# A change to a kernel

A Trainium2 kernel in raw Bass. Each change is traced through the code before it is run; then its result is given, and at the end why.

## The inputs

From the reference program:

~~~python
D_MODEL = 1024
BATCH = 1
SEQ = 256
DEPTH = 2
CTX_LEN = 256
GRID_W = 64
Q_BLOCK = 128
ROPE_BASE = 10000.0
NORM_EPS = 1e-6
MLA_HEADS = 8
MLA_NOPE = 64
MLA_ROPE = 32
MLA_V = 64
Q_LORA = 256
KV_LORA = 128
MLA_WIDTH = MLA_HEADS * MLA_V
CONV_CH = 512
CONV_WIDTH = 31
DIFF_HEADS = 4
DIFF_HD = 64
DIFF_WIDTH = DIFF_HEADS * 2 * DIFF_HD
N_BRANCH = 3
IN_SPLITS = (Q_LORA, KV_LORA, MLA_ROPE, 2 * CONV_CH, DIFF_WIDTH, DIFF_WIDTH, DIFF_WIDTH, N_BRANCH * D_MODEL)
IN_COLS = Q_LORA + KV_LORA + MLA_ROPE + 2 * CONV_CH + 3 * DIFF_WIDTH + N_BRANCH * D_MODEL
N_GROUPS = 4
EXPERTS_PER_GROUP = 8
N_EXPERTS = N_GROUPS * EXPERTS_PER_GROUP
TOP_K_IN_GROUP = 2
EXPERT_FF = 256
kernel_name = 'hybrid_mla_conformer_diffattn_hmoe_block'
~~~

The reference program's inputs, by name, type and shape:

~~~text
x: float32 [1, 256, 1024]
c: float32 [1, 1024]
ctx: float32 [1, 256, 1024]
c_ctx: float32 [1024]
w_ada: float32 [2, 1024, 6144]
b_ada: float32 [2, 6144]
norm1_g: float32 [2, 1024]
w_in: float32 [2, 1024, 6048]
q_norm_g: float32 [2, 256]
w_uq: float32 [2, 256, 768]
kv_norm_g: float32 [2, 128]
w_ukv: float32 [2, 128, 1024]
conv_w: float32 [2, 31, 512]
conv_b: float32 [2, 512]
conv_ln_g: float32 [2, 512]
conv_ln_b: float32 [2, 512]
lam_q1: float32 [2, 64]
lam_k1: float32 [2, 64]
lam_q2: float32 [2, 64]
lam_k2: float32 [2, 64]
diff_subln_g: float32 [2, 128]
w_o_mla: float32 [2, 512, 1024]
w_o_conv: float32 [2, 512, 1024]
w_o_diff: float32 [2, 512, 1024]
w_out: float32 [2, 1024, 1024]
norm2_g: float32 [2, 1024]
w_rg: float32 [2, 1024, 4]
b_rg: float32 [2, 4]
w_re: float32 [2, 1024, 32]
b_re: float32 [2, 32]
w_gate: float32 [2, 32, 1024, 256]
w_up: float32 [2, 32, 1024, 256]
w_down: float32 [2, 32, 256, 1024]
final_g: float32 [1024]
~~~

## The kernel

This version passes the check below. Parts that the changes do not touch are left out, as marked.

~~~python
import math
from contextlib import ExitStack
import numpy as np
import concourse.bass as bass
from concourse import mybir
D = 1024
KD = D // 128
SEQ, CTX = 256, 256
T = CTX + SEQ
DEPTH = 2
GRID_W = 64
ROPE_BASE = 10000.0
# ... lines 13 to 15 left out
CC, CW = 512, 31
HD, DH = 4, 64
NG, EG, FF = 4, 8, 256
NE = NG * EG
CT = CC // 128
# ... lines 21 to 24 left out
NRING = 3
NADA = 12
OVER = 15
NSLOT = 6
OVER_AT = 12
NB = (NE + 1, NE)
# ... lines 31 to 54 left out
def build(nc, a):
    f32, i32 = mybir.dt.float32, mybir.dt.int32
    ALU, ACT, AX = mybir.AluOpType, mybir.ActivationFunctionType, mybir.AxisListType
    MUL, ADD, SUB = ALU.mult, ALU.add, ALU.subtract
# ... lines 59 to 61 left out
    def sem(name):
        return ctx.enter_context(nc.semaphore(name))
    def grid(ap, n):
        return ap.rearrange("p (n m) -> p n m", n=n)
    with ctx:
# ... lines 67 to 85 left out
        yt = [arena[:, 16384 + T * c:16384 + T * c + T] for c in range(4)] + [yt_more[:, c] for c in range(3)] + [arena[:, 43760:44272]]
        outw = [grid(arena[:, 4096 * n:4096 * n + 4096], KD) for n in range(2)]
# ... lines 88 to 97 left out
        st = sb("st", [128, 16])
# ... lines 99 to 105 left out
        yg = grid(arena[:, 0:8192], 8)
# ... lines 107 to 144 left out
        full = {"a": sem("act_tile_full"), "d": sem("dve_tile_full")}
        empty = {"a": sem("act_tile_empty"), "d": sem("dve_tile_empty")}
        number = {"a": {}, "d": {}}
        ring_ready = [sem(f"ring_ready{s}") for s in range(NRING)]
        unit_end = {}
        loaded = sem("inputs_loaded")
        cvec_loaded, ident_loaded, vec_loaded = sem("cvec_loaded"), sem("ident_loaded"), sem("vec_loaded")
        x_loaded = [sem(f"x_loaded{t}") for t in range(4)]
        router_loaded, fing_loaded = sem("router_loaded"), sem("fing_loaded")
        hid_half = sem("hid_half")
        gu_ready = [sem(f"gu_ready{j}") for j in range(NSLOT)]
        wd_ready = [sem(f"wd_ready{j}") for j in range(NSLOT)]
        passed = sem("waits_passed")
        lam_sums, lam_exps = sem("lam_sums"), sem("lam_exps")
        consts_set = sem("consts_set")
        silc_tanh, silc_ready = sem("silc_tanh"), sem("silc_ready")
        dve_step, pool_step = sem("dve_step"), sem("pool_step")
        out_ready, out_stored = sem("out_ready"), sem("out_stored")
        NAMES = ["scaled", "sq_ready", "ms_ready", "rs_ready", "xn_a", "xn_d", "shifted_a", "shifted_d", "stat_ready", "recip_ready",
                 "conv_v", "conv_sq", "conv_scaled", "conv_act", "conv_out",
                 "rope_part", "rope_pool", "kr_ready", "pool_set", "scores", "scores_max", "exp_ready",
                 "probs_ready", "pt_full", "pt_ready", "pv_full", "attn_out", "merge_part", "yt_ready", "g1_ready",
# ... lines 167 to 177 stand in the diff
            return n + l * LAYER0[name]
        def dprob(u):
            return P[:, 2 * (u % 2):2 * (u % 2) + 2, :]
# ... lines 181 to 193 left out
        def merge_done(l, r0, r1):
            done = []
            for r_ in range(r0, r1):
# ... lines 197 to 201 left out
                for at, unit_, after in ((GATES // 2, "mg", 0), (GATES, "mg", 1), (ALL, "mo", 0)):
                    if r == at - 1:
                        done.append(("ada", 0, (f"mg{2 * b + after}" if unit_ == "mg" else f"mo{b}", l, 0)))
                    if (r_ - KD) % ALL == at - 1 and r_ >= KD:
# ... lines 206 to 211 stand in the diff
            eng.wait_ge(sm, value)
            eng.sem_inc(passed, 1)
        def con_at(n):
# ... lines 215 to 249 left out
        def _(pe):
# ... lines 251 to 253 left out
            def begin(b, name):
                n = len(number[b]) + 1
                made["a"], made["d"] = int(b == "a"), int(b == "d")
                assert (name not in number[b])
                number[b][name] = n
                bank = pools[b][n % len(pools[b])]
                if bank in newest:
                    pe.wait_ge(empty[b], newest[bank])
                newest[bank] = n
                bank_of[name] = PS[bank]
                return PS[bank]
# ... lines 265 to 267 left out
            def end(b, ins):
                ins.then_inc(full[b], 1)
# ... lines 270 to 273 left out
            def mm(out, w, rhs, start, stop):
                return nc.tensor.matmul(out, w, rhs, start=start, stop=stop)
# ... lines 276 to 301 left out
            def column_tile(b, name, w, q0, cols=128, kk=KD, src=None, shifted=False):
                ps = begin(b, name)
                for k in range(kk):
                    if shifted:
                        pe.wait_ge(S[0]["shifted_a" if k < 4 else "shifted_d"], 2 * (k % 4 + 1))
# ... lines 307 to 314 left out
            def turn_x(l, kind, q, t, src=None):
                s = S[l]
                src = xn[:, t % 2, :] if src is None else src
                for half, ready in ((0, "xn_a"), (1, "xn_d")):
                    pe.wait_ge(s[ready], q + 1)
                    ps = begin("ad"[half], (kind, l, t, half))
                    for k in range(4):
                        last = nc.tensor.transpose(ps[:, 128 * k:128 * k + 128],
                                                   src[:, 512 * half + 128 * k:512 * half + 128 * k + 128], ident)
                    end("ad"[half], last)
# ... lines 325 to 347 left out
            for l in range(DEPTH):
                s = S[l]
                q0 = 0 if l == 0 else CTX
                qt0 = q0 // 128
                if l == 1:
                    for q, t in enumerate((2, 3)):
                        turn_x(1, "n1", q, t)
                    for b, half in (("a", 0), ("d", 1)):
                        pe.wait_ge(empty[b], number[b][("n1", 1, 3, half)])
                def glu_tiles(j):
                    w = unit(("glu", l, j))[:, 0:4096].rearrange("p (k n m) -> p k n m", k=KD, n=4)
                    for i in range(2):
                        column_tile("a", ("gluG", l, 2 * j + i), lambda k: w[:, k, 2 * i + 1, :], q0, 128, KD, h,
                                    shifted=l == 0 and i == j == 0)
# ... lines 362 to 371 left out
                for i, (c0, cols, qq) in enumerate(((0, 128, q0), (128, 128, q0), (256, 128, 0))):
                    if l == 1 and i == 2:
                        for b, half in (("a", 0), ("d", 1)):
                            pe.wait_ge(empty[b], number[b][("n1", 1, 1, half)])
# ... lines 376 to 421 left out
                for t in range(4):
                    ps = begin("a", ("dv", l, t))
                    for k in range(KD):
                        last = mm(ps[:, :], h[:, k, t * 128:t * 128 + 128], w[:, k, :], k == 0, k == KD - 1)
                    end("a", last)
# ... lines 427 to 431 left out
                def conv_norm(u):
                    if u == 0:
                        pe.wait_ge(s["conv_v"], seen(l, "conv_v", 1))
                        sums(("lnM", l), [cv[:, c, q0:T] for c in range(CT)], "d")
                    elif u == 5:
                        pe.wait_ge(s["conv_sq"], CT)
                        sums(("lnV", l), [lora[:, c, q0:T] for c in range(CT)])
                def gate_step(b, c, k):
                    if c % 4 == 0 and k == 0:
                        unit((f"mg{2 * b + c // 4}", l, 0))
                    if k == 0:
                        begin("a", ("gate", l, c, b))
                    w = ring[:, unit_no[(f"mg{2 * b + c // 4}", l, 0)] % NRING, :].rearrange("p (c k m) -> p c k m", c=4, k=KD)
                    ins = mm(bank_of[("gate", l, c, b)][:, 0:T - q0], w[:, c % 4, k, :], h[:, k, q0:T], k == 0, k == KD - 1)
                    if k == KD - 1:
                        end("a", ins)
                        if c % 4 == 3:
                            used((f"mg{2 * b + c // 4}", l, 0), "a")
                def branch_step(b, c, k):
                    if c == 0 and k == 0:
                        unit((f"mo{b}", l, 0))
                        if b == 0:
                            pe.wait_ge(s["conv_out"], CT)
# ... lines 455 to 480 left out
                pe.wait_ge(s["rope_pool"], seen(l, "rope_pool", 3))
                pe.wait_ge(s["pool_set"], seen(l, "pool_set", 2))
# ... lines 483 to 568 left out
                TT = 4 - qt0
                NX = 4
                C = (T - q0) // 8
# ... lines 572 to 588 stand in the diff
                        last = mm(ps[:, 0:NG + NE], h[:, k, 128 * t:128 * t + 128], wr[:, k, :], k == 0, k == KD - 1)
                    end("d", last)
                    for half in range(2):
                        ps = begin("a", ("back", l, t, half))
                        for k in range(4):
                            last = nc.tensor.transpose(ps[:, 128 * k:128 * k + 128],
                                                       h[:, 4 * half + k, 128 * t:128 * t + 128], ident)
                        end("a", last)
                def rank_tile(j):
                    pe.wait_ge(s["mask_ready"], seen(l, "mask_ready", j + 1))
                    for t in range(j, TT + 1):
                        last = mm(PS[7][:, t * 32:t * 32 + 32], ones[:, :] if j < t else rcon_at("tri"), big[4][:, j, :],
                                  j == t == 0, (j, t) == (TT - 1, TT))
# ... lines 602 to 619 stand in the diff
                    spread_rows(l, "g2", ada[l], 5 * KD, TOK)
                def slots(name, ready, n):
                    ps = begin("d", (name, l))
                    pe.wait_ge(s["place_ready"], seen(l, "place_ready", ready))
                    for m in range(2):
                        for t in range(TT):
                            first, final = (m, t) == (0, 0), (m, t) == (1, TT - 1)
                            if n == NE:
                                for g in range(GS):
                                    last = mm(ps[C * g:C * g + C, 0:NE // GS], place[l][:, m, t, 0:C], what[l][:, m, t, g:n:GS], first, final)
# ... lines 630 to 646 left out
                def gather_turn(g):
                    pe.wait_ge(s[f"xg_ready{g % 2}"], 16 * (g // 2 + 1))
                    if g:
                        pe.wait_ge(s["xgt_ready"], GS * g)
                    r = 128 if g < NE // GS else C
                    for k in range(KD):
# ... lines 653 to 661 stand in the diff
                    last.then_inc(full_sem, 1)
                def hidden_turn(par, full_sem):
                    for k in range(2):
                        last = nc.tensor.transpose(PS[0][:, k * C:k * C + C], hid[0:C, par, k * 128:k * 128 + 128],
                                                   ident[0:C, 0:C])
                    last.then_inc(full_sem, 1)
                def down_products(par, slot, full_sem):
                    w = grid(slot, 2)
                    for k in range(2):
                        for n in range(2):
                            last = mm(PS[6 + par][64 * n:64 * n + C, :], hidt[:, par, k * C:k * C + C],
                                      w[:, k, n * 512:n * 512 + 512], k == 0, k == 1)
# ... lines 674 to 684 stand in the diff
                        pe.wait_ge(s["hidt_ready"], e)
                    hidden_turn(e % 2, s["ht_full"])
                def do_down(e):
                    pe.wait_ge(wd_ready[e % NSLOT], 16 * loads_of_slot(l, e))
                    pe.wait_ge(s["hidt_ready"], e + 1)
                    if e >= 2:
                        pe.wait_ge(s["y_act"], e - 1)
                    down_products(e % 2, wd[e % NSLOT], s["y_full"])
                gather_turn(0)
                for e in range(NB[l]):
# ... lines 695 to 707 left out
                with pe.If(nx > X0):
                    pe.wait_ge(s["y_act"], NB[l])
# ... lines 710 to 727 left out
                pe.wait_ge(s["y_act"], NB[l])
# ... lines 729 to 732 left out
        def _(act):
# ... lines 734 to 749 left out
            def row_root(s, q, t):
                c, r = q % 2, 4 + q % 2
                f(xn[:, t % 2, :], x[:, t, :], ACT.Square, accum_out=st[:, c:c + 1]).then_inc(s["sq_ready"], 1)
                act.wait_ge(s["sq_ready"], q + 1)
                f(st[:, r:r + 1], st[:, c:c + 1], ACT.Sqrt, scale=1.0 / D, bias=eps).then_inc(s["ms_ready"], 1)
            def row_norm(s, q, t):
                row_root(s, q, t)
                act.wait_ge(s["rs_ready"], q + 1)
                f(xn[:, t % 2, 0:512], x[:, t, 0:512], ACT.Copy, scale=st[:, 4 + q % 2:5 + q % 2]).then_inc(s["xn_a"], 1)
            def shifted(l, kind, which, t):
                ps = take((kind, l, t, 0))
                v = 1 if t < 2 else 0
                for k in range(4):
                    ins = f(h[:, k, 128 * t:128 * t + 128], ps[:, 128 * k:128 * k + 128], ACT.Identity,
                            scale=mod[l][:, which * KD + k, v:v + 1], bias=ada[l][:, 3 * KD * which + k, v:v + 1])
                give(ins)
# ... lines 766 to 774 left out
            for t in range(4):
                act.wait_ge(x_loaded[t], 16)
                f(xs[:, t, :], x[:, t, :], ACT.Square, accum_out=st[:, t:t + 1]).then_inc(S[0]["sq_ready"], 1)
            act.wait_ge(S[0]["sq_ready"], 4)
            f(st[:, 4:8], st[:, 0:4], ACT.Sqrt, scale=1.0 / D, bias=eps).then_inc(S[0]["ms_ready"], 4)
            act.wait_ge(S[0]["rs_ready"], 4)
            for t in range(4):
                f(xs[:, t, 0:512], x[:, t, 0:512], ACT.Copy, scale=st[:, 4 + t:5 + t]).then_inc(S[0]["xn_a"], 1)
# ... lines 783 to 793 left out
            for l in range(DEPTH):
                s = S[l]
                q0 = 0 if l == 0 else CTX
                qt0, NQ = q0 // 128, T - q0
# ... lines 798 to 808 left out
                else:
                    for q, t in enumerate((2, 3, 0, 1)):
                        act.wait_ge(S[0]["resid"], 8 + q + 1)
# ... lines 812 to 851 left out
                act.wait_ge(empty["d"], Dn[("gluA", l, CT - 1)])
# ... lines 853 to 878 left out
                def conv_norm(u):
                    if u == 2:
                        act.wait_ge(empty["d"], Dn[("lnM", l)])
                        for c in range(CT):
                            f(lora[:, c, q0:T], cv[:, c, q0:T], ACT.Square).then_inc(s["conv_sq"], 1)
                    elif u == 5:
                        ps = take(("lnV", l))
                        give(f(lora[:, 3, q0:T], ps[:, 0:NQ], ACT.Sqrt, scale=1.0 / CC, bias=eps))
                    elif u == 9:
                        for c in range(CT):
                            act.wait_ge(s["conv_scaled"], c + 1)
                            f(cv[:, c, q0:T], cv[:, c, q0:T], ACT.Identity, scale=0.5,
                              bias=vec_at(l, "ln_b")[:, c:c + 1]).then_inc(s["conv_act"], 1)
                            act.wait_ge(s["conv_act"], 2 * c + 1)
                            f(lora[:, c, q0:T], cv[:, c, q0:T], ACT.Tanh).then_inc(s["conv_act"], 1)
                AU, DU = attn_units(l)
# ... lines 895 to 919 left out
                def gate(b, c):
# ... lines 921 to 923 left out
                    if b == 0 and c == KD - 1:
                        act.wait_ge(s["conv_out"], CT)
                    if b == 2:
                        act.wait_ge(s["merge_part"], seen(l, "merge_part", c + 1))
# ... lines 928 to 963 left out
                def h2_store(t):
                    for half in range(2):
                        ps = take(("back", l, t, half))
                        if t - qt0 >= 2:
                            act.wait_ge(s[f"h2_stored{t % 2}"], seen(l, f"h2_stored{t % 2}", 16))
                        give(f(h2t[:, t % 2, 512 * half:512 * half + 512], ps[:, :], ACT.Copy))
                    act.wait_ge(empty["a"], A[("back", l, t, 1)])
                    act.dma_start(h2d[l][(t - qt0) * 128:(t - qt0) * 128 + 128, :], h2t[:, t % 2, :]).then_inc(s[f"h2_stored{t % 2}"], 16)
# ... lines 972 to 981 stand in the diff
                    act.wait_ge(s["xn_d"], 4)
                    for half in range(2):
                        r = slice(64 * half, 64 * half + 64)
                        ps = take(("g2", l, 0, half))
# ... lines 986 to 989 left out
                C = NQ // 8
                GS = 128 // C
                def xgt_copy(e):
                    act.wait_ge(s["xgt_full"], e // GS + 1)
                    if e >= 2:
                        act.wait_ge(s["gu_full"], e - 1)
# ... lines 996 to 999 left out
                def gate_tanh(e):
                    act.wait_ge(s["gu_full"], e + 1)
# ... lines 1002 to 1004 left out
                def y_out(e):
                    p = e % 2
                    act.wait_ge(s["y_full"], e + 1)
                    if e >= 2:
                        act.wait_ge(s[f"y_stored{p}"], 16 * (e // 2))
                    f(yy[0:64 + C, p, :], PS[6 + p][0:64 + C, :], ACT.Copy).then_inc(s["y_act"], 1)
# ... lines 1011 to 1022 left out
                with act.If(nx > X0):
                    act.wait_ge(s["y_stored0"], 16 * ((NB[l] + 1) // 2))
# ... lines 1025 to 1041 left out
            for q, t in ((6, 2), (7, 3)):
                act.wait_ge(S[1]["resid"], 4 + q - 5)
                row_root(S[1], q, t)
        @block.vector
        def _(dve):
# ... lines 1047 to 1049 left out
            def step(ins):
                own[0] += 1
                ins.then_inc(dve_step, 1)
                dve.wait_ge(dve_step, own[0])
# ... lines 1054 to 1068 left out
            def scales(l, which):
                dve.wait_ge(empty["d"], max(Dn[("adaT", l, u)] for u in {0: (0, 1, 2, 3), 1: (8, 9), 2: (4, 5)}[which]))
                if which == 2:
                    V.tensor_scalar(mod[l][:, 16:24, :], ada[l][:, 16:24, :], 0.5, None, MUL).then_inc(S[l]["g1_ready"], 1)
                    dve.wait_ge(S[l]["g1_ready"], seen(l, "g1_ready", 1))
# ... lines 1074 to 1076 left out
                ins = stt(mod[l][:, which * KD:which * KD + KD, :], ada[l][:, c0:c0 + KD, :], 1.0, g, ADD, MUL)
                if which == 0:
                    ins.then_inc(S[l]["scaled"], 1)
                else:
                    step(ins)
            def row_rstd(s, q):
                dve.wait_ge(s["ms_ready"], q + 1)
                r = st[:, 4 + q % 2:5 + q % 2]
                V.reciprocal(r, r).then_inc(s["rs_ready"], 1)
# ... lines 1086 to 1092 stand in the diff
                dve.wait_ge(S[l]["scaled"], seen(l, "scaled", 1))
                v = 1 if t < 2 else 0
                for k in range(4, KD):
# ... lines 1096 to 1111 stand in the diff
            V.memset(ones[:, :], 1.0).then_inc(consts_set, 1)
            step(V.memset(silz, 0.0))
            step(V.memset(small[:, :], 0.0))
            V.memset(small[:, 0:1], EPS).then_inc(consts_set, 1)
            dve.wait_ge(silc_tanh, 1)
            step(stt(silc[:, 0:16], silc[:, 0:16], 1.0, silc[:, 16:32], ADD, MUL))
            V.tensor_scalar(silz.rearrange("p (k n) -> p k n", k=KD)[:, :, 0:2], silc[:, 0:16].rearrange("p (k n) -> p k n", k=KD),
                            0.5, None, MUL).then_inc(silc_ready, 1)
            dve.wait_ge(S[0]["ms_ready"], 4)
            V.reciprocal(st[:, 4:8], st[:, 4:8]).then_inc(S[0]["rs_ready"], 4)
            dve.wait_ge(S[0]["rs_ready"], 4)
            for t in range(4):
                V.tensor_scalar(xs[:, t, 512:1024], x[:, t, 512:1024], st[:, 4 + t:5 + t], None, MUL).then_inc(S[0]["xn_d"], 1)
# ... lines 1125 to 1137 left out
            dve.wait_ge(S[0]["scaled"], seen(0, "scaled", 1))
            dve.wait_ge(empty["d"], Dn[("n1", 0, 3, 1)])
            for k in range(4, KD):
                for v, t0, t1 in ((1, 0, CTX), (0, CTX, T)):
                    V.tensor_scalar(h[:, k, t0:t1], h[:, k, t0:t1], mod[0][:, k, v:v + 1], ada[0][:, k, v:v + 1], MUL, ADD) \
                        .then_inc(S[0]["shifted_d"], 1)
# ... lines 1144 to 1162 left out
            for l in range(DEPTH):
                s = S[l]
                q0 = 0 if l == 0 else CTX
                qt0, NQ = q0 // 128, T - q0
# ... lines 1167 to 1173 left out
                def conv(n):
                    for tap, c in CONV[conv_at[0]:conv_at[0] + n]:
                        w_ = vec_at(l, "conv_w")[:, c * CW + tap:c * CW + tap + 1]
                        src = up[:, c, seqs, tap:tap + 256]
# ... lines 1178 to 1192 left out
                dve.wait_ge(s["pool_set"], seen(l, "pool_set", 1))
# ... lines 1194 to 1227 left out
                V.tensor_tensor(kr, kr, krt, op=ADD).then_inc(s["kr_ready"], 1)
                def swapped_sin(dst, src, nth, wait):
                    dve.wait_ge(s["rope_pool"], seen(l, "rope_pool", wait)) if wait else dve.wait_ge(s["recip_ready"], 1)
                    for o_, i_ in ((0, 1), (1, 0), (2, 3), (3, 2)):
                        ins = V.tensor_tensor(dst[32 * o_:32 * o_ + 32], src[32 * i_:32 * i_ + 32, :, CTX:T],
                                              con_at("sin_d")[32 * i_:32 * i_ + 32, :].unsqueeze(1).to_broadcast([32, HD, SEQ]),
                                              op=MUL)
                    ins.then_inc(s["rope_part"], 1)
# ... lines 1236 to 1243 left out
                dve.wait_ge(s["rope_pool"], seen(l, "rope_pool", 1))
                V.stream_shuffle(Pq, qa[64:96, :, CTX:T], swap).then_inc(s["rope_part"], 1)
# ... lines 1246 to 1254 left out
                def conv_norm(u):
# ... lines 1256 to 1260 left out
                    elif u == 7:
                        dve.wait_ge(empty["a"], A[("lnV", l)])
                        step(V.reciprocal(lora[:, 3, q0:T], lora[:, 3, q0:T]))
                        for c in range(CT):
                            stt(cv[:, c, q0:T], cv[:, c, q0:T], vec_at(l, "ln_g")[:, c:c + 1], lora[:, 3, q0:T]).then_inc(s["conv_scaled"], 1)
                    elif u == 11:
                        for c in range(CT):
                            dve.wait_ge(s["conv_act"], 2 * c + 2)
                            stt(cv[:, c, q0:T], lora[:, c, q0:T], 1.0, cv[:, c, q0:T], ADD, MUL).then_inc(s["conv_out"], 1)
# ... lines 1270 to 1290 left out
                def probs_d(u):
# ... lines 1292 to 1296 left out
                    stt(p0, p0, am[:, c + 6:c + 7], p1, MUL, ADD).then_inc(s["probs_ready"], 1)
# ... lines 1298 to 1357 left out
                C = NQ // 8
                half_up = 1.0 / (2 * C) - 0.5
                iota = rcon_at(f"place{l}")
                def logits_in(t):
                    ps = take(("router", l, qt0 + t))
                    give(V.tensor_tensor(lg[:, t, :], ps[:, 0:NG + NE], vec_at(l, "b_r"), op=ADD))
                def top2(t):
                    def c(n):
                        return col[n][:, t:t + 1]
                    glog, logits = lg[:, t, 0:NG], lg[:, t, NG:]
                    g1_, g2_ = g4[1][:, t, :], g4[2][:, t, :]
                    b0, b1, m0, m1 = B0[:, t, :], B1[:, t, :], M[0][:, t, :], M[1][:, t, :]
                    dve.wait_ge(empty["d"], Dn[("router", l, qt0 + t)])
                    step(V.reduce_max(c(0), glog, AX.X))
                    step(stt(g1_, glog, c(0), rcon_at("desc4"), ALU.is_equal, MUL))
                    step(V.reduce_max(c(1), g1_, AX.X))
                    step(V.tensor_scalar(g2_, g1_, c(1), -3.0e38, ALU.is_lt, MUL))
                    step(V.tensor_tensor(b0.rearrange("p (g e) -> p g e", g=NG), logits.rearrange("p (g e) -> p g e", g=NG),
                                         g2_.unsqueeze(2).to_broadcast([128, NG, EG]), op=ADD))
                    step(V.reduce_max(c(2), b0, AX.X))
                    step(stt(b1, b0, c(2), rcon_at("desc32"), ALU.is_equal, MUL))
                    step(V.reduce_max(c(1), b1, AX.X))
                    step(V.tensor_scalar(m0, b1, c(1), None, ALU.is_equal))
                    step(stt(b0, m0, -3.1e38, b0, MUL, ADD))
                    step(V.reduce_max(c(3), b0, AX.X))
                    step(stt(b1, b0, c(3), rcon_at("desc32"), ALU.is_equal, MUL))
                    step(V.reduce_max(c(1), b1, AX.X))
                    step(V.tensor_scalar(m1, b1, c(1), None, ALU.is_equal))
                    V.tensor_tensor(big[4][:, t, :], m0, m1, op=ADD).then_inc(s["mask_ready"], 1)
                    for m, m_ in ((0, m0), (1, m1)):
                        ins = V.tensor_scalar(what[l][:, m, t, 0:NE], m_, rcon_at("tok")[:, t:t + 1], None, MUL)
                    if t == nt - 1:
                        ins.then_inc(s["chosen_ready"], 1)
                    for m, m_ in ((0, m0), (1, m1)):
                        V.tensor_scalar(what[l][:, m, t, NE:2 * NE], m_, dest_at[:, m, t:t + 1], None, MUL)
                for t in range(qt0, 4):
                    v = 1 if t < 2 else 0
                    for half in range(2):
                        ps = take(("out", l, t, half))
                        if (t, half) == (qt0, 0):
                            dve.wait_ge(empty["a"], A[("g1", l, TOK[-1], 1)])
                        cols = slice(512 * half, 512 * half + 512)
                        tmp = xn[:, t % 2, cols]
                        V.tensor_tensor(tmp, ps[:, :], rows[:, v, cols], op=MUL).then_inc(empty["d"], 1)
                        dve.wait_ge(empty["d"], Dn[("out", l, t, half)])
# ... lines 1403 to 1416 stand in the diff
                    return c[:, 0:nt].unsqueeze(2).to_broadcast([128, nt, n])
                def row(r, n):
# ... lines 1419 to 1436 left out
                    V.tensor_scalar(d_[:, 0:n], ps[:, 0:n], rcon_at("half"), None, ADD)
# ... lines 1438 to 1447 left out
                for m in range(2):
                    ins = V.tensor_tensor(what[l][:, m, :, 2 * NE:3 * NE], M[m], over(col[8 + m], NE), op=MUL)
# ... lines 1450 to 1456 left out
                def overflow(part):
# ... lines 1458 to 1472 left out
                    elif part == 4:
                        for m in range(2):
                            ins = V.tensor_tensor(B67[:, m * nt:m * nt + nt, :], B0, M[m], op=MUL)
# ... lines 1476 to 1479 left out
                    elif part == 5:
                        for m in range(2):
                            ins = V.tensor_tensor(B67[:, m * nt:m * nt + nt, :], B0, M[m], op=MUL)
# ... lines 1483 to 1494 left out
                    elif part == 7:
# ... lines 1496 to 1498 left out
                        for m in range(2):
                            for n, val in enumerate((rcon_at("tok")[:, 0:nt], dest_at[:, m, 0:nt], col[8 + m][:, 0:nt])):
                                ins = V.tensor_tensor(what[l][:, m, :, 16 * n:16 * n + 16], hot[:, m * nt:m * nt + nt, :],
                                                      val.unsqueeze(2).to_broadcast([128, nt, 16]), op=MUL)
                        ins.then_inc(s["over_ready"], 1)
                def hidden(e):
# ... lines 1505 to 1508 left out
                    stt(hid[0:C, p, :], gt[0:C, p, :], 1.0, PS[4 + p][0:C, 0:FF], ADD, MUL).then_inc(hid_half, 1)
                    dve.wait_ge(hid_half, NB[0] * l + e + 1)
                    stt(hid[0:C, p, :], hid[0:C, p, :], (wslot[0:C, e:e + 1] if e < NE else wslot_o[0:C, 0:1]), PS[4 + p][64:64 + C, 0:FF]).then_inc(s["hid_ready"], 1)
                def hidden_copy(e):
                    p = e % 2
                    dve.wait_ge(s["ht_full"], e + 1)
                    if e >= 2:
                        dve.wait_ge(s["y_full"], e - 1)
                    V.tensor_copy(hidt[:, p, 0:2 * C], PS[0][:, 0:2 * C]).then_inc(s["hidt_ready"], 1)
                def y_scaled(e):
                    p = e % 2
                    dve.wait_ge(s["y_full"], e + 1)
                    if e >= 2:
                        dve.wait_ge(s[f"y_stored{p}"], 16 * (e // 2))
                    V.tensor_tensor(yy[0:64 + C, p, :], PS[6 + p][0:64 + C, :], g2_halves[0:64 + C, :], op=MUL).then_inc(s["y_act"], 1)
# ... lines 1524 to 1538 left out
                with dve.If(nx > X0):
                    if l == 1:
                        dve.wait_ge(s["y_stored0"], 16 * ((NB[l] + 1) // 2))
                    def extra(j):
                        dve.wait_ge(s["ov_act"], 3 * j + 2)
                        stt(hid[0:C, 0, :], gt[0:C, 0, :], 1.0, PS[4][0:C, 0:FF], ADD, MUL).then_inc(s["ov_dve"], 1)
# ... lines 1545 to 1553 left out
                        with dve.Fori(1, OVER - X0) as j:
                            with dve.If(nx > j + X0):
                                extra(j)
# ... lines 1557 to 1564 stand in the diff
                    mixed(0, 0, 2)
                    mixed(0, 1, 3)
# ... lines 1567 to 1574 stand in the diff
                stt(h[:, 0:2, :].rearrange("p k n -> p (k n)") if t == 2 else h[:, 2:4, :].rearrange("p k n -> p (k n)"),
                    x[:, t, :], r, fing).then_inc(out_ready, 1)
        @block.gpsimd
        def _(pool):
            A, Dn = number["a"], number["d"]
            own = [0]
            G = nc.gpsimd
            def step(ins):
                own[0] += 1
                ins.then_inc(pool_step, 1)
                pool.wait_ge(pool_step, own[0])
            for l in range(DEPTH):
                s = S[l]
                q0 = 0 if l == 0 else CTX
                qt0, NQ = q0 // 128, T - q0
                nt = 4 - qt0
                if l == 1:
                    pool.wait_ge(S[0]["y_full"], NB[0])
                G.memset(arena[:, 16384:16384 + CT * 2 * UP], 0.0).then_inc(s["pool_set"], 1)
                pool.wait_ge(s["pool_set"], seen(l, "pool_set", 1))
# ... lines 1595 to 1597 left out
                G.tensor_copy(ka[64:96, :, :], lora[64:96, 3:4, :].to_broadcast([32, HA, T])).then_inc(s["pool_set"], 1)
                pool.wait_ge(s["pool_set"], seen(l, "pool_set", 2))
                def rotate(part, rows, q, t, cos, sin, heads):
                    pool.wait_ge(s["rope_part"], seen(l, "rope_part", part))
# ... lines 1602 to 1607 left out
                    G.tensor_tensor(q[r, :, CTX:T], q[r, :, CTX:T], t, op=ADD).then_inc(s["rope_pool"], 1)
                    pool.wait_ge(s["rope_pool"], seen(l, "rope_pool", part))
# ... lines 1610 to 1614 left out
                for b, done in ((1, "merge_part"), (2, "yt_ready")):
                    for c in range(KD):
                        pool.wait_ge(empty["d"], Dn[("branch", l, c, b)])
                        G.tensor_tensor(yt[c][:, q0:T], yt[c][:, q0:T], gt8[:, c, q0:T], op=ADD).then_inc(s[done], 1)
                    pool.wait_ge(s[done], seen(l, done, KD))
                C = NQ // 8
                TOKS, YROWS = NQ, 4 * NQ
                pool.wait_ge(s["tables_ready"], seen(l, "tables_ready", 1))
                for p in range(2):
                    pool.wait_ge(s[f"h2_stored{p}"], seen(l, f"h2_stored{p}", 16 * (nt // 2)))
# ... lines 1625 to 1632 left out
                def scatter(e):
                    p = e % 2
                    pool.wait_ge(s["y_act"], e + 1)
                    to = dest[0:64 + C, e:e + 1] if e < NE else dest_o[0:64 + C, 0:1]
# ... lines 1637 to 1657 left out
                with pool.If(nx > X0):
                    def extra(j):
                        if isinstance(j, int):
                            pool.wait_ge(s["xgt_full"], NE // GS + X0)
                        G.tensor_copy(icol[0:C, :], idx_o[0:C, bass.ds(j + X0, 1)]).then_inc(s["ov_icol"], 1)
                        G.tensor_copy(dcol[0:64 + C, :], dest_o[0:64 + C, bass.ds(j + X0, 1)]).then_inc(s["ov_icol"], 1)
                        G.tensor_copy(wcol[0:C, :], wslot_o[0:C, bass.ds(j + X0, 1)]).then_inc(s["ov_icol"], 1)
# ... lines 1665 to 1670 left out
                        wait_apart(pool, s["ov_stored"], 16 * j + 16)
                    extra(0)
                    with pool.If(nx > X0 + 1):
# ... lines 1674 to 1683 stand in the diff
            sp.dma_start(silc[:, 16:32], a["cvec"]).then_inc(cvec_loaded, 16)
            first_con = CON["pick"][1]
            for t in range(4):
# ... lines 1687 to 1689 left out
            def load(n):
                kind, l, i = units[n]
                slot, src = ring[:, n % NRING, :], a[kind[:2] if kind[:2] in ("mg", "mo") else kind]\
# ... lines 1693 to 1696 left out
                sp.dma_start(slot[:, 0:src.shape[1]], src).then_inc(ring_ready[n % NRING], 16)
            n = 0
            for l in range(DEPTH):
                s = S[l]
                nx_d = 4 if l == 0 else 2
                gu, wd = slot_places(ring_of[l])
                while n < len(units) and (l == 1 or n < first_of_layer1):
# ... lines 1704 to 1707 left out
                    if n == NRING + 2:
                        sp.dma_start(con[:, first_con:], a["con"][:, first_con:]).then_inc(loaded, 16)
                        sp.dma_start(rcon, a["rcon"]).then_inc(loaded, 16)
                        sp.dma_start(wr, a["router"][0]).then_inc(router_loaded, 16)
                b_last = Dn[("branch", l, KD - 1, 1)]
                sp.wait_ge(full["d"], b_last)
                sp.dma_start(outw[0].rearrange("p k n -> p (k n)"), a["out_w"][l, 0]).then_inc(s["outw_ready0"], 16)
                if l == 1:
                    sp.wait_ge(s["xn_a"], 4)
                    sp.wait_ge(s["xn_d"], 4)
                    sp.dma_start(fing, a["final_g"].to_broadcast([128, D])).then_inc(fing_loaded, 16)
                sp.wait_ge(s["pv_full"], len(attn_units(l)[0]) // 2 + len(attn_units(l)[1]))
                sp.dma_start(outw[1].rearrange("p k n -> p (k n)"), a["out_w"][l, 1]).then_inc(s["outw_ready1"], 16)
                def expert_gu(e):
# ... lines 1722 to 1729 stand in the diff
                        sp.wait_ge(s["y_full"], e - NSLOT + 1)
                    sp.dma_start(wd[j], a["w_down"][l, e]).then_inc(wd_ready[j], 16)
                last = [unit_end[units[n - NRING + i]] for i in range(3)]
# ... lines 1733 to 1737 left out
                sp.wait_ge(s["yt_ready"], seen(l, "yt_ready", KD))
# ... lines 1739 to 1744 left out
                expert_wd(3)
                expert_gu(4)
# ... lines 1747 to 1754 stand in the diff
                    sp.dma_start(wr, a["router"][1]).then_inc(router_loaded, 16)
                for e in range(NSLOT, NE):
# ... lines 1757 to 1759 left out
                X0 = NB[l] - NE
                def block_loads(j):
                    e = sp.value_load(meta[l][0:1, bass.ds(j, 1)], min_val=0, max_val=NE - 1)
                    return [(gu[2][:, 2048 * m:2048 * m + 2048].unsqueeze(1), a[n_][l][bass.ds(e, 1)].rearrange("e p n -> p e n"))
                            for m, n_ in enumerate(("w_gate", "w_up"))] \
                        + [(wd[2].unsqueeze(1), a["w_down"][l][bass.ds(e, 1)].rearrange("e p n -> p e n"))]
                if X0:
# ... lines 1767 to 1774 stand in the diff
                    sp.wait_ge(s["gu_full"], NE if X0 else 27)
                    sp.wait_ge(s["y_full"], NB[l] if X0 else 27)
                    def extra(j):
                        for to, src in block_loads(j + X0):
                            sp.dma_start(to, src).then_inc(s["ov_w"], 16)
# ... lines 1780 to 1785 left out
                for p in range(2):
                    sp.wait_ge(s[f"y_stored{p}"], 16 * ((NB[l] + 1 - p) // 2))
                ym = yd[l].rearrange("(m t p two) d -> m t p (two d)", m=2, p=128, two=2)
                for t in ((2, 3, 0, 1) if l == 0 else (2, 3)):
                    n_ = t - (0 if l == 0 else 2)
                    for m in range(2):
                        sp.dma_start(yg[:, 2 * n_ + m, :], ym[m, n_]).then_inc(s[f"yg_ready{t}"], 16)
# ... lines 1793 to 1817 left out
    for n_, v in (("desc4", np.arange(NG, 0, -1)), ("desc32", np.arange(NE, 0, -1)), ("nth", np.arange(OVER)),
                  ("place0", np.arange(64)), ("place1", np.where(np.arange(64) < 32, np.arange(64), -1)), ("block", np.arange(1, 17)),
                  ("tok", tok_ - BIG), ("dest0", np.concatenate([2 * tok_, 2 * (tok_ + T)], 1) - BIG),
                  ("dest1", np.concatenate([2 * tok_[:, 0:2], 2 * (tok_[:, 0:2] + SEQ)], 1) - BIG),
                  ("half", BIG + (np.arange(128)[:, None] >= 64))):
# ... lines 1823 to 1889 left out
~~~

## The check

Each version is built for the chip and then run in the instruction-level simulator with its race detector on. The run must end, and the outputs must be finite and agree with the reference within bounds. A version can fail by a data race, a semaphore race, a deadlock, NaN or inf, wrong values, a read of memory that it has not written, or a refusal by the build. The simulator fills memory that was never written with NaN and refuses most reads of bytes that still belong to an earlier tile.

## Change 1, to the kernel above

~~~diff
--- before.py
+++ after.py
@@ -167,11 +167,11 @@
                  "outw_ready0", "outw_ready1", "resid", "h2_stored0", "h2_stored1", "gexp_in", "gexp", "mask_ready", "rank_full", "chosen_ready", "what_ready", "place_ready",
                  "tables_ready", "over_ready", "over_tables",
                  "xg_ready0", "xg_ready1", "xgt_full", "xgt_ready", "gu_full", "gtanh", "hid_ready", "ht_full", "hidt_ready",
-                 "y_full", "y_act", "y_stored0", "y_stored1", "yg_ready0", "yg_ready1", "yg_ready2", "yg_ready3", "yg_sum",
+                 "y_full", "y_act", "y_stored0", "y_stored1", "yg_ready0", "yg_ready1", "yg_ready2", "yg_ready3",
                  "ov_w", "ov_icol", "ov_xg", "ov_pe", "ov_act", "ov_dve", "ov_stored"]
         LAYER0 = {"mask_ready": 4, "rank_full": 1, "chosen_ready": 1, "gexp_in": 1, "gexp": 1, "what_ready": 1, "tables_ready": 2, "over_ready": 1, "over_tables": 1,
                   "scaled": 1, "place_ready": 2, "kr_ready": 1, "g1_ready": 1, "conv_v": 1, "outw_ready0": 16, "outw_ready1": 16,
-                  "h2_stored0": 32, "h2_stored1": 32, "rope_part": 3, "rope_pool": 3, "pool_set": 2, "merge_part": 8, "yt_ready": 8, "yg_sum": 3}
+                  "h2_stored0": 32, "h2_stored1": 32, "rope_part": 3, "rope_pool": 3, "pool_set": 2, "merge_part": 8, "yt_ready": 8}
         both = {n: sem(n) for n in LAYER0}
         S = [{n: both[n] if n in LAYER0 else sem(f"{n}_{l}") for n in NAMES} for l in range(DEPTH)]
         def seen(l, name, n):
@@ -206,6 +206,8 @@
                         b_ = (r_ - KD) // ALL
                         done.append(("adaT", 0, (f"mg{2 * b_ + after}" if unit_ == "mg" else f"mo{b_}", l, 0)))
             return done
+        def gu_count(l, e):
+            return 32 * loads_of_slot(l, e) + (96 if l == 1 and e % NSLOT == NE % NSLOT else 0)
         def loads_of_slot(l, e):
             return e // NSLOT + 1 + l * len(range(e % NSLOT, NB[0], NSLOT))
         def wait_apart(eng, sm, value):
@@ -572,17 +574,18 @@
                 GS = 128 // C
                 pe.wait_ge(empty["d"], len(number["d"]))
                 pools["d"] = (1, 3, 5)
+                def out_part(ps, t, half, k0, k1):
+                    for k in range(k0, k1):
+                        last = mm(ps[:, :], yt[k][:, 128 * t:128 * t + 128], outw[half][:, k, :], k == 0, k == KD - 1)
+                    return last
                 def out_tile(t, half):
                     if t == qt0:
                         pe.wait_ge(s[f"outw_ready{half}"], seen(l, f"outw_ready{half}", 16))
                     ps = begin("d", ("out", l, t, half))
-                    for k in range(KD):
-                        last = mm(ps[:, :], yt[k][:, 128 * t:128 * t + 128], outw[half][:, k, :], k == 0, k == KD - 1)
-                    end("d", last)
-                def router_tile(t):
+                    end("d", out_part(ps, t, half, 0, KD))
+                def router_part(ps, t):
                     if t == qt0:
                         pe.wait_ge(router_loaded, 16 * (l + 1))
-                    ps = begin("d", ("router", l, t))
                     pe.wait_ge(empty["a"], number["a"][("n2", l, t, 0)])
                     pe.wait_ge(empty["d"], number["d"][("n2", l, t, 1)])
                     for k in range(KD):
@@ -602,18 +605,19 @@
                     if j == TT - 1:
                         last.then_inc(s["rank_full"], 1)
                 pe.wait_ge(s["yt_ready"], seen(l, "yt_ready", KD))
-                for t in range(qt0, 4):
+                out_tile(qt0, 0)
+                out_tile(qt0, 1)
+                for t in range(qt0 + 1, 4):
                     out_tile(t, 0)
-                    if t > qt0:
-                        turn_x(l, "n2", NX + t - 1 - qt0, t - 1)
-                    out_tile(t, 1)
-                    if t > qt0:
-                        router_tile(t - 1)
-                    if t > qt0 + 1:
-                        rank_tile(t - 2 - qt0)
+                    turn_x(l, "n2", NX + t - 1 - qt0, t - 1)
+                    logits = begin("d", ("router", l, t - 1))
+                    ps = begin("d", ("out", l, t, 1))
+                    out_part(ps, t, 1, 0, 4)
+                    router_part(logits, t - 1)
+                    end("d", out_part(ps, t, 1, 4, KD))
+                    rank_tile(t - 1 - qt0)
                 turn_x(l, "n2", NX + 3 - qt0, 3)
-                router_tile(3)
-                rank_tile(TT - 2)
+                router_part(begin("d", ("router", l, 3)), 3)
                 rank_tile(TT - 1)
                 if l == 1:
                     pe.wait_ge(empty["d"], number["d"][("adaT", 1, NADA - 1)])
@@ -653,9 +657,11 @@
                         last = nc.tensor.transpose(PS[2 + k // 4][:, k % 4 * 128:k % 4 * 128 + r],
                                                    xg[0:r, g % 2, k * 128:k * 128 + 128], ident[0:r, 0:r])
                     last.then_inc(s["xgt_full"], 1)
-                def up_products(par, slot, full_sem):
+                def up_products(par, slot, full_sem, quarters=None):
                     w = slot.rearrange("p (g k m) -> p g k m", g=2, k=KD)
                     for k in range(KD):
+                        if quarters and k % 2 == 0:
+                            pe.wait_ge(quarters[0], quarters[1] + 16 * k)
                         for g in range(2):
                             last = mm(PS[4 + par][64 * g:64 * g + C, 0:FF], xgt[:, par, k * C:k * C + C], w[:, g, k, :],
                                       k == 0, k == KD - 1)
@@ -674,11 +680,11 @@
                     last.then_inc(full_sem, 1)
                 gu, wd = slot_places(ring_of[l])
                 def do_up(e):
-                    pe.wait_ge(gu_ready[e % NSLOT], 32 * loads_of_slot(l, e))
+                    pe.wait_ge(gu_ready[e % NSLOT], gu_count(l, e))
                     pe.wait_ge(s["xgt_ready"], e + 1)
                     if e >= 2:
                         pe.wait_ge(s["hid_ready"], e - 1)
-                    up_products(e % 2, gu[e % NSLOT], s["gu_full"])
+                    up_products(e % 2, gu[e % NSLOT], s["gu_full"], (gu_ready[e % NSLOT], gu_count(l, e)) if e == NB[l] - 1 else None)
                 def do_hidden(e):
                     pe.wait_ge(s["hid_ready"], e + 1)
                     if e >= 1:
@@ -972,10 +978,9 @@
                 for t in range(qt0, 4):
                     if t > qt0:
                         shifted(l, "n2", 1, t - 1)
+                        h2_store(t - 1)
                     act.wait_ge(s["resid"], 2 * (t - qt0) + 2)
                     row_norm(s, 4 + t - qt0, t)
-                    if t > qt0:
-                        h2_store(t - 1)
                 shifted(l, "n2", 1, 3)
                 h2_store(3)
                 if l == 1:
@@ -1086,7 +1091,10 @@
                 dve.wait_ge(s["rs_ready"], q + 1)
                 return r
             def row_norm(s, q, t):
-                r = row_rstd(s, q)
+                row_rstd(s, q)
+                row_half(s, q, t)
+            def row_half(s, q, t):
+                r = st[:, 4 + q % 2:5 + q % 2]
                 V.tensor_scalar(xn[:, t % 2, 512:1024], x[:, t, 512:1024], r, None, MUL).then_inc(s["xn_d"], 1)
             def shifted(l, kind, which, t):
                 ps = take((kind, l, t, 1))
@@ -1096,16 +1104,15 @@
                     ins = V.tensor_scalar(h[:, k, 128 * t:128 * t + 128], ps[:, 128 * (k - 4):128 * (k - 4) + 128],
                                           mod[l][:, which * KD + k, v:v + 1], ada[l][:, 3 * KD * which + k, v:v + 1], MUL, ADD)
                 give(ins)
-            def mixed(l, t, nth):
+            def mixed(l, t, nth, between=None):
                 v, n = 1 if t < 2 else 0, 2 * (t - (0 if l == 0 else 2))
-                if nth:
-                    dve.wait_ge(S[l]["yg_sum"], seen(l, "yg_sum", nth))
-                else:
-                    dve.wait_ge(S[l][f"yg_ready{t}"], 32)
-                    step(V.tensor_tensor(yg[:, n, :], yg[:, n, :], yg[:, n + 1, :], op=ADD))
+                dve.wait_ge(S[l][f"yg_ready{t}"], 32)
+                step(V.tensor_tensor(yg[:, n, :], yg[:, n, :], yg[:, n + 1, :], op=ADD))
                 if l == 0:
                     dve.wait_ge(empty["a"], A[("g2", l, v, 1)])
                     step(V.tensor_tensor(yg[:, n, :], yg[:, n, :], rows[:, v, :], op=MUL))
+                if between:
+                    between()
                 V.tensor_tensor(x[:, t, :], x[:, t, :], yg[:, n, :], op=ADD).then_inc(S[l]["resid"], 1)
                 dve.wait_ge(S[l]["resid"], 2 * (4 - (0 if l == 0 else 2)) + nth + 1)
             BOTH = [(1, 0, CTX), (0, CTX, T)]
@@ -1403,14 +1410,11 @@
                         V.tensor_tensor(x[:, t, cols], x[:, t, cols], tmp, op=ADD).then_inc(s["resid"], 1)
                         if half == 0 and t > qt0:
                             shifted(l, "n2", 1, t - 1)
+                            logits_in(t - 1 - qt0)
+                            top2(t - 1 - qt0)
                     dve.wait_ge(s["resid"], 2 * (t - qt0) + 2)
                     row_norm(s, 4 + t - qt0, t)
-                    if t > qt0:
-                        logits_in(t - 1 - qt0)
-                    if t == 3:
-                        shifted(l, "n2", 1, 3)
-                    if t > qt0:
-                        top2(t - 1 - qt0)
+                shifted(l, "n2", 1, 3)
                 logits_in(nt - 1)
                 top2(nt - 1)
                 def over(c, n):
@@ -1557,8 +1561,8 @@
                 if l == 0:
                     scales(1, 0)
                     mixed(0, 2, 0)
-                    mixed(0, 3, 1)
-                    row_norm(S[1], 0, 2)
+                    mixed(0, 3, 1, lambda: row_rstd(S[1], 0))
+                    row_half(S[1], 0, 2)
                     row_norm(S[1], 1, 3)
                     shifted(1, "n1", 0, 2)
                     shifted(1, "n1", 0, 3)
@@ -1567,8 +1571,9 @@
                     row_norm(S[1], 2, 0)
                     row_norm(S[1], 3, 1)
             s = S[1]
+            mixed(1, 2, 0)
+            mixed(1, 3, 1)
             for q, t in ((6, 2), (7, 3)):
-                mixed(1, t, q - 6)
                 r = row_rstd(s, q)
                 if t == 2:
                     dve.wait_ge(fing_loaded, 16)
@@ -1674,10 +1679,6 @@
                         with pool.Fori(1, OVER - X0) as j:
                             with pool.If(nx > j + X0):
                                 extra(j)
-                for t in (3, 0, 1) if l == 0 else (3,):
-                    n_ = 2 * (t - qt0)
-                    pool.wait_ge(s[f"yg_ready{t}"], 32)
-                    G.tensor_tensor(yg[:, n_, :], yg[:, n_, :], yg[:, n_ + 1, :], op=ADD).then_inc(s["yg_sum"], 1)
         @block.sync
         def _(sp):
             Dn, A = number["d"], number["a"]
@@ -1722,8 +1723,10 @@
                     j = e % NSLOT
                     if e >= NSLOT:
                         sp.wait_ge(s["gu_full"], e - NSLOT + 1)
-                    for m, n_ in enumerate(("w_gate", "w_up")):
-                        sp.dma_start(gu[j][:, 2048 * m:2048 * m + 2048], a[n_][l, e]).then_inc(gu_ready[j], 16)
+                    n = 2048 if e < NB[l] - 1 else 512
+                    for c in range(0, 2048, n):
+                        for m, n_ in enumerate(("w_gate", "w_up")):
+                            sp.dma_start(gu[j][:, 2048 * m + c:2048 * m + c + n], a[n_][l, e][:, c:c + n]).then_inc(gu_ready[j], 16)
                 def expert_wd(e):
                     j = e % NSLOT
                     if e >= NSLOT:
@@ -1747,8 +1750,7 @@
                 sp.wait_ge(s["resid"], 2 * nx_d)
                 expert_wd(0)
                 expert_wd(4)
-                for p in range(2):
-                    sp.wait_ge(s[f"h2_stored{p}"], seen(l, f"h2_stored{p}", 8 * nx_d))
+                sp.wait_ge(s["xg_ready0"], 16)
                 expert_wd(5)
                 expert_gu(5)
                 if l == 0:
@@ -1767,8 +1769,9 @@
                     sp.wait_ge(s["gu_full"], NE - NSLOT + 1)
                     sp.wait_ge(s["y_full"], NE - NSLOT + 1)
                     gate_, up_, down_ = block_loads(0)
-                    sp.dma_start(*gate_).then_inc(gu_ready[2], 16)
-                    sp.dma_start(*up_).then_inc(gu_ready[2], 16)
+                    for c in range(0, 2048, 512):
+                        for to, src in (gate_, up_):
+                            sp.dma_start(to[:, :, c:c + 512], src[:, :, c:c + 512]).then_inc(gu_ready[2], 16)
                     sp.dma_start(*down_).then_inc(wd_ready[2], 16)
                 nx = sp.value_load(meta[l][0:1, 15:16], min_val=0, max_val=OVER)
                 with sp.If(nx > X0):
~~~

### Trace

1. Hunks in order.
 - `yg_sum` leaves NAMES and LAYER0.
 - `gu_count(l, e)` is new, over `gu_ready`.
 - PE out/router loop: the router group now sits inside the out(t,1) group, and `rank_tile` moves (PS[7], banks 1, 3, 5).
 - `up_products` gains `quarters`, extra waits on `gu_ready`, and `do_up` passes them for `e == NB[l] - 1`.
 - ACT: `h2_store(t - 1)` moves before the `resid` wait.
 - DVE: `row_half` is split out, `mixed` always sums on DVE and takes `between`, `logits_in`/`top2` move earlier, and the final norm runs both `mixed` calls first.
 - Pool: the yg sums and their `yg_ready` waits go.
 - SP: the last expert's gate/up load is cut in four, `h2_stored` waits become `xg_ready0 >= 16`, and `block_loads(0)` is cut in four.

2. `yg_sum`: does any user remain? The printed uses were in `mixed` and the Pool loop, and both are removed. `mixed` now waits `yg_ready{t}` for 32, the total of two DMAs, so every increment must be in. That closes.

3. PE loop at l=0, t=1. The "d" order is out(1,0)=n, n2 half 1=n+1, router=n+2, out(1,1)=n+3. Ends come as n, n+1, then router at n+2 inside `router_part`, then n+3. Does DVE take in that order? It takes out(t,0), then `shifted` (n2), `logits_in` (router), `top2`, then out(t,1). It matches.
 Banks rotate through three, so n+3 reuses the bank of n. `begin` waits for `empty["d"]` at n, which DVE gives after its multiply of out(t,0). The two open groups, n+2 and n+3, lie in different banks, so neither start flag clears the other's bits.

4. Could the loop deadlock? `router_part(logits, t-1)` waits for n2's ACT and DVE halves; both come before anything that needs out(t,1). ACT then runs `h2_store(t-1)`, needing "back", which PE makes in the same `router_part`. ACT's wait for `resid` 2*(t-qt0)+2 needs DVE's out(t,1), which PE finishes next. `rank_tile(t-1-qt0)` needs `mask_ready` from `top2(t-1-qt0)`, which DVE runs before taking out(t,1). No cycle. The last trip, t=3, ranks index TT-2, and the tail ranks TT-1, so all indices are ranked once.

5. Is PS[7] free for the earlier `rank_tile(0)`? The wait on `mask_ready` implies that the router tile was consumed, and that tile waited for ACT's n2 copy. Earlier ACT readers precede that copy on ACT's in-order queue. The "a" pool list is in left-out lines; nothing printed points to a conflict.

6. `xn[:, t % 2]`: out(t,0) overwrites the buffer that `turn_x(t-2)` read. That transpose precedes the PE's out(t,0) end, which DVE has taken. Closed.

7. `mixed(0, 3, 1, lambda: row_rstd(S[1], 0))`: ACT makes `ms_ready` for q=0 after `resid` 9, which `mixed(0,2,0)` gives (8+0+1). So the wait inside is satisfiable. `row_half` reads st after `rs_ready`, and ACT's Square into xn[0] finished before `ms_ready`. In layer 1 the two `mixed` calls give `resid` 5 and 6, and ACT waits 4+q-5 = 5 and 6. Fine.

8. Pool's removed waits: layer 1 now starts its arena memset after `S[0]["y_full"]` reaches 33 and after its own overflow branch, each extra ending in `wait_apart` on `ov_stored`. The memset starts at column 16384, while `yg` is 0:8192. What else lies there late in layer 0 is in left-out lines.

9. SP's `xg_ready0 >= 16`: the gather runs on Pool after both `h2_stored` waits, and nothing printed makes it need expert 5. It implies the removed waits. Its increments for g=2 come only after PE consumed g=0, by the printed `xg_ready` use; the gather's own waits are left out.

10. Totals of `gu_ready`. Layer 0, e=32, slot 2: earlier loads e=2, 8, 14, 20, 26 give 160. The cut load adds 8*16=128, so 288. `gu_count(0,32)` = 32*6 = 192; the waits are 192 at k=0, 224 at k=2, 256 at k=4, 288 at k=6. Layer 1, e=2: 32*7+96 = 320 = 288+32, right. Layer 1, e=31, slot 1: 192 from layer 0 plus 160 is 352; waits are 384, 416, 448, 480, and the total is 352+128 = 480. Counts agree, and each 512-column piece holds two k tiles of 256, so addresses agree too.

11. Does a value of 192 name the first quarter? The eight DMAs are issued by `for c in range(0, 2048, 512)` with `.then_inc(gu_ready[2], 16)`, and no SP wait stands between them. All eight can be in flight on one semaphore. The Trainium skill's page "DMA: Bandwidth & Descriptors" says completion is not FIFO per issuing engine, and that with two DMAs in flight on one semaphore a partial threshold can be filled by a later DMA's increments. So 192 may be met by increments from quarters 2 to 4 while gate quarter 1 is still landing. The next lines read `w[:, g, k, :]` at once. Only k=6's wait takes the full sum and is safe; k=0, 2 and 4 are ambiguous.

12. Is there another order that closes it? SP's earlier waits, `gu_full >= NE - NSLOT + 1`, separate this load from the previous user of the slot, not the pieces from each other. PE's `xgt_ready` and `hid_ready` waits say nothing about weights. The same holds in layer 1 through `expert_gu(31)`. The earlier code waited only for the sum of the pair, and other streams use separate semaphores (`ring_ready`, `x_loaded`, `y_stored0/1`), so a partial wait on printed in-flight DMAs is new here.

13. Weighing: the orderings, banks and totals of the other hunks close on the printed lines. The intermediate `gu_ready` waits can be met by different increments on every run that reaches the last block, already in layer 0. The same fault is also an unordered read of weights, but its direct form is the ambiguous wait. The forecast is a semaphore race, with the residual chance that the checker takes one queue's DMAs as completing in order.

Verdict before the run: it fails with a semaphore race (chance of passing: 14 in 100).

### Result

The version failed with a semaphore race.

~~~text
SemaphoreRace: PE (I-2991) waits for semaphore $120 gu_ready2 >= 192, which can be met by SP (I-11393) (incremented it to 176), SP (I-11394) (incremented it to 192) and also by SP (I-11411) (incremented it to 272), SP (I-11412) (incremented it to 288): on hardware the wait may pass after either.
~~~

## Trying a fix

Steps 11 and 12 found this: PE's wait `gu_ready2 >= 192` can be met by SP's increments to 176 and 192, or by those to 272 and 288 from the last quarter. Each quarter needs its own count, in `expert_gu(31)` too. The printed allocations likely leave about one semaphore of 256 on the core, of which some are reserved, so the spent `x_loaded[1..3]` serve.

~~~diff
--- before.py
+++ after.py
@@ -208,5 +208,5 @@
             return done
         def gu_count(l, e):
-            return 32 * loads_of_slot(l, e) + (96 if l == 1 and e % NSLOT == NE % NSLOT else 0)
+            return 32 * loads_of_slot(l, e)
         def loads_of_slot(l, e):
             return e // NSLOT + 1 + l * len(range(e % NSLOT, NB[0], NSLOT))
@@ -661,6 +661,6 @@
                     w = slot.rearrange("p (g k m) -> p g k m", g=2, k=KD)
                     for k in range(KD):
-                        if quarters and k % 2 == 0:
-                            pe.wait_ge(quarters[0], quarters[1] + 16 * k)
+                        if quarters and k in (2, 4, 6):
+                            pe.wait_ge(x_loaded[k // 2], quarters)
                         for g in range(2):
                             last = mm(PS[4 + par][64 * g:64 * g + C, 0:FF], xgt[:, par, k * C:k * C + C], w[:, g, k, :],
@@ -685,5 +685,5 @@
                     if e >= 2:
                         pe.wait_ge(s["hid_ready"], e - 1)
-                    up_products(e % 2, gu[e % NSLOT], s["gu_full"], (gu_ready[e % NSLOT], gu_count(l, e)) if e == NB[l] - 1 else None)
+                    up_products(e % 2, gu[e % NSLOT], s["gu_full"], 16 + 32 * (l + 1) if e == NB[l] - 1 else None)
                 def do_hidden(e):
                     pe.wait_ge(s["hid_ready"], e + 1)
@@ -1727,5 +1727,6 @@
                     for c in range(0, 2048, n):
                         for m, n_ in enumerate(("w_gate", "w_up")):
-                            sp.dma_start(gu[j][:, 2048 * m + c:2048 * m + c + n], a[n_][l, e][:, c:c + n]).then_inc(gu_ready[j], 16)
+                            sp.dma_start(gu[j][:, 2048 * m + c:2048 * m + c + n], a[n_][l, e][:, c:c + n]) \
+                                .then_inc(x_loaded[c // 512] if c else gu_ready[j], 16)
                 def expert_wd(e):
                     j = e % NSLOT
@@ -1772,5 +1773,6 @@
                     for c in range(0, 2048, 512):
                         for to, src in (gate_, up_):
-                            sp.dma_start(to[:, :, c:c + 512], src[:, :, c:c + 512]).then_inc(gu_ready[2], 16)
+                            sp.dma_start(to[:, :, c:c + 512], src[:, :, c:c + 512]) \
+                                .then_inc(x_loaded[c // 512] if c else gu_ready[2], 16)
                     sp.dma_start(*down_).then_inc(wd_ready[2], 16)
                 nx = sp.value_load(meta[l][0:1, 15:16], min_val=0, max_val=OVER)
~~~

Each wait now takes the full sum of its pair: `gu_ready` gains 32 per load, and `x_loaded[1..3]` stand at 16, then 48 in layer 0 and 80 in layer 1. SP's `gu_full` waits order the new increments after the old waits. The risks are a left-out use of `x_loaded` and a second fault behind the first, in the moved tiles or the arena memset. The printed counts favour a pass. Chance of passing: 77 in 100.

The patched version passed the check.

The run confirms that full sums of 32 per quarter end the race; it was not run on a chip. The patch cures the fault and keeps the quarter loads overlapped, giving up only the separate meaning of `x_loaded[1..3]`. Three new semaphores would be another place to mend, if the kernel gave up enough others for them. "Likely leave about one semaphore of 256" is a guess from the printed allocations. `expert_gu(31)` was not tested alone.

## Why change 1 failed

The rule comes from the message: where several DMAs in flight share a semaphore, a wait for part of their increments does not show which piece has landed. The Trainium skill's DMA page agrees, since completion is not FIFO per issuing engine. Before the change PE waited for the full sum of the one gate/up pair loaded for the block. By the skill page a chip could read stale weights.

The trace in hindsight. The forecast was right, and step 11 decided it. Step 10's sums hold on recount, in both layers. Steps 5, 8 and 9 leaned on left-out lines (the "a" pool, the arena layout, the gather's waits). The patched version leaves those orders as the change made them, so its pass suggests that they hold under this check and does not settle them. The waits at k=2 and k=4, and layer 1's, are not named by the message; they are likely the same fault.

To carry over. When one load is split into several DMAs and the consumer waits for part of them, check that every increment which a wait does not count is ordered after that wait or after the increments that it counts; correct totals and issue order do not identify which piece has landed.
